# A change to a kernel

A Trainium2 kernel in raw Bass. Each change is traced through the code before it is run; then its result is given, and at the end why.

## The inputs

From the reference program:

~~~python
D_MODEL = 1024
BATCH = 1
SEQ = 256
DEPTH = 1
HQ_A = 8
HKV_A = 2
DH_A = 64
WINDOW = 128
BLOCK_A = 128
H_B = 4
DK_B = 128
DV_B = 256
GK_RANK = 16
GATE_NORMALIZER = 16.0
CHUNK_B = 64
SUB_B = 16
D_FF = 2816
CONV_W = 3
EPS = 1e-6
QA_W = HQ_A * DH_A
KVA_W = HKV_A * DH_A
QKB_W = H_B * DK_B
VB_W = H_B * DV_B
SPLITS = (QA_W, KVA_W, KVA_W, QKB_W, QKB_W, VB_W, VB_W, GK_RANK, D_MODEL, D_MODEL)
IN_W = QA_W + 2 * KVA_W + 2 * QKB_W + 2 * VB_W + GK_RANK + 2 * D_MODEL
DEPTH_2 = 2
N_EVEN = (DEPTH_2 + 1) // 2
N_ODD = DEPTH_2 // 2
POOL_WINDOWS = (2, 4, 8, 16)
POOL_GROUPS = len(POOL_WINDOWS)
POOL_GROUP_DIM = D_MODEL // POOL_GROUPS
SSM_EXPAND = 2
SSM_D_INNER = SSM_EXPAND * D_MODEL
SSM_HEAD_DIM = 64
SSM_N_HEADS = SSM_D_INNER // SSM_HEAD_DIM
SSM_N_GROUPS = 8
SSM_HEADS_PER_GROUP = SSM_N_HEADS // SSM_N_GROUPS
SSM_D_STATE = 128
SSM_CONV = 4
SSM_CHUNK = 128
SSM_BC_DIM = SSM_N_GROUPS * SSM_D_STATE
SSM_CONV_DIM = SSM_D_INNER + 2 * SSM_BC_DIM
N_EXPERTS = 8
def setup_inputs(seed=0):
    out = dict(first_inputs(seed))
    for name, value in second_inputs(seed + 1).items():
        if name != "x":
            out[name + "_2"] = value
    return out
def setup_inputs(seed=0):
    import zlib
    import numpy as np
    out = dict(_drawn_inputs(seed))
    spreads = {}
    factors = {'q_norm_g': 2.897, 'k_norm_g': 3.176, 'sinks': 9.761, 'conv_b': 2.866}
    for name, (base, spread) in spreads.items():
        noise = np.random.default_rng([zlib.crc32(name.encode()), seed]).standard_normal(out[name].shape)
        drawn = base * np.exp(spread * noise) if base else spread * noise
        out[name] = jnp.asarray(drawn.astype(out[name].dtype))
    for name, factor in factors.items():
        out[name] = (out[name] * factor).astype(out[name].dtype)
    return out
~~~

## The kernel

This version passes the check below. Parts that the changes do not touch are left out, as marked.

~~~python
import concourse.bass as bass
from concourse import mybir
from contextlib import ExitStack
F32 = mybir.dt.float32
F32R = mybir.dt.float32r
BF16 = mybir.dt.bfloat16
I32 = mybir.dt.int32
ALU = mybir.AluOpType
ACT = mybir.ActivationFunctionType
AX = mybir.AxisListType
P = 128
S = 256
T = S // P
D = 1024
DC = D // P
EPS, SSM_EPS = 1e-6, 1e-5
QA, KVA, QKB, VB, GKR = 512, 128, 512, 1024, 16
DH, HKV, GQ = 64, 2, 4
HB, DKB, DVB = 4, 128, 256
# ... lines 20 to 34 left out
NE, FE = 8, 3584
MAX_TASKS = NE + (2 * S - NE) // P
UC = 2048
RAW, SPL = 6, 3
WB = 512
def schedule():
    first, at = {}, 0
    for name, n in (("in", 24), ("wa", 2), ("wb", 4), ("wo", 4), ("ffn0", 33), ("pool", 1), ("ffn1", 33),
                    ("dt", 1), ("xbc", 16), ("z", 8), ("sout", 8), ("moe", 0)):
        first[name] = at
        at += n
    return first
UNIT = schedule()
# ... lines 48 to 59 left out
def bcast(ap, axis, n):
    a = ap.unsqueeze(axis)
    shape = list(a.shape)
    shape[axis] = n
    return a.to_broadcast(shape)
def block_kernel(nc, I, out, stop="all"):
    ctx = ExitStack()
    with ctx:
        def sb(name, shape, dt=F32):
            return ctx.enter_context(nc.sbuf_tensor(name, shape, dt))
        def sem(name):
            return ctx.enter_context(nc.semaphore(name))
        def rows(w):
            return w.rearrange("(k p) n -> p k n", p=P)
# ... lines 74 to 84 left out
        x_v = I["x"][0].rearrange("(t p) d -> p t d", p=P)
# ... lines 86 to 92 left out
        a1_hi = nc.alloc_sbuf_tensor_at("a1_hi", [P, DC, S], F32R, offset=A1_AT)
        a1_lo = nc.alloc_sbuf_tensor_at("a1_lo", [P, DC, S], F32R, offset=A1_AT + 4 * DC * S)
# ... lines 95 to 97 left out
        vec = sb("vec", [P, 3 * P])
# ... lines 99 to 104 left out
        wr = sb("wr", [P, DC, NE])
        tasks = sb("tasks", [1, 16], I32)
        ident, upper, lower, ones = (cst[:, k * P:(k + 1) * P] for k in range(4))
        amask = cst[:, 4 * P:6 * P]
        iota_row, iota_col = cst[:, 6 * P:7 * P], cst[:, 7 * P:7 * P + 1]
        wgk = sm[0:GKR, 0:8, :].rearrange("p a b -> p (a b)")
        sinks, dt_bias, a_log, d_skip = rowv[:, 0:8], rowv[:, 8:40], rowv[:, 40:72], rowv[:, 72:104]
        ss, sd, rstd = stat[:, 0:2], stat[:, 2:4], stat[:, 4:6]
        def region(at, *dims):
            n = 1
            for d in dims:
                n *= d
            v = arena[:, at:at + n]
            if len(dims) == 2:
                v = v.rearrange("p (a b) -> p a b", a=dims[0])
            if len(dims) == 3:
                v = v.rearrange("p (a b c) -> p a b c", a=dims[0], b=dims[1])
            return v
        V_MIX, V_FFN, V_CB, V_CW, V_BGK, V_G2, V_QG, V_KG, VA_N = 0, 8, 16, 38, 104, 108, 110, 111, 112
        V_POOL, V_DENSE, V_SSD, V_MOE, V_GN, V_SCB = (P + n for n in (0, 8, 16, 24, 32, 48))
        VB_N = 80
        V_SCW = 2 * P
        TMP = 11808
# ... lines 128 to 140 stand in the diff
        tile_done = sem("tile_done")
        N_CONST = 10 + 4 * 7
        class Chain:
            def __init__(self, eng, name, rounds=0, per=0):
                self.eng, self.sem, self.n, self.base, self.per = eng, sem(name), 0, rounds, per
            def link(self, ins):
                self.n += 1
                ins.then_inc(self.sem, 1)
                self.eng.wait_ge(self.sem, self.base * self.per + self.n)
# ... lines 150 to 154 left out
        PHASES = ["mix", "ffn0", "pool", "ffn1", "ssd", "all"]
        level = PHASES.index(stop)
        UPD = {"mix": 4, "ffn0": 8, "pool": 12, "ffn1": 16, "ssd": 20}
        def used(u, rounds=0):
            return RAW * rounds + u + 1
        def load(sp, u, src, rounds=0, part=None):
            if u >= RAW:
                sp.wait_ge(lo_done, RAW * rounds + u - RAW + 1)
            k, n = src.shape[-2], src.shape[-1]
            dst = raw[:, u % RAW, 0:k * n].rearrange("p (k n) -> p k n", k=k) if part is None else part
            return sp.dma_start(dst, src).then_inc(raw_full[u % RAW], 16)
        LAST = [UNIT["ffn0"], UNIT["pool"], UNIT["ffn1"], UNIT["dt"], UNIT["moe"], UNIT["moe"] + 1000][level]
        def split_hi(act, u, rounds=0):
            if u >= LAST:
                return
            act.wait_ge(raw_full[u % RAW], 16 * rounds + 16 * (u // RAW + 1))
            if u >= SPL:
                act.wait_ge(unit_used, RAW * rounds + u - SPL + 1)
            for part in (slice(0, UC // 2), slice(UC // 2, UC)):
                nc.scalar.activation(w_hi[:, u % SPL, part], raw[:, u % RAW, part], ACT.Copy).then_inc(hi_done, 1)
        def split_lo(dve, u, rounds=0):
            if u >= LAST:
                return
            for n, part in enumerate((slice(0, UC // 2), slice(UC // 2, UC))):
                dve.wait_ge(hi_done, 2 * RAW * rounds + 2 * u + n + 1)
                last = nc.vector.tensor_tensor(w_lo[:, u % SPL, part], raw[:, u % RAW, part],
                                               w_hi[:, u % SPL, part].bitcast(F32), ALU.subtract)
            last.then_inc(lo_done, 1)
# ... lines 183 to 186 left out
        def mm_rows(pe, u, banks, rounds=0, n=WB, halves=(0, 1), turn=None, middle=None):
            for half in halves:
                pe.wait_ge(lo_done, RAW * rounds + u + half + 1)
                slot = (u + half) % SPL
                for k in range(4):
# ... lines 192 to 194 left out
                    for t in range(T):
                        cols = slice(k * n, (k + 1) * n)
                        last = mm3(banks[t][:, 0:n], a0_hi[:, kc, t * P:(t + 1) * P], a0_lo[:, kc, t * P:(t + 1) * P],
# ... lines 198 to 201 left out
        def mm_cols(pe, u, outs, rounds=0, n=WB, turn=None):
            for half in range(2):
                pe.wait_ge(lo_done, RAW * rounds + u + half + 1)
                slot = (u + half) % SPL
                for k in range(4):
                    kc = 4 * half + k
                    if turn:
                        pe.wait_ge(turn_lo, 2 * TURN[turn] + kc + 1)
                    for f in range(n // P):
                        cols = slice(k * n + f * P, k * n + (f + 1) * P)
# ... lines 212 to 222 stand in the diff
                        mm = mm3(banks[2 * t + half][:, :], lh, ll, w_hi[:, slot, cols], w_lo[:, slot, cols],
                                 first and k == 0, last_one and k == nk - 1)
            mm.then_inc(unit_used, 1)
        def mm_down_last(pe, u, src_hi, src_lo, banks, nk=2):
            pe.wait_ge(lo_done, u + 1)
            slot = u % SPL
            for t in range(T):
                for k in range(nk):
                    lh, ll = src_hi[:, k, t * P:(t + 1) * P], src_lo[:, k, t * P:(t + 1) * P]
                    for half in range(2):
                        cols = slice(k * D + half * 512, k * D + (half + 1) * 512)
                        mm = mm3(banks[2 * t + half][:, :], lh, ll, w_hi[:, slot, cols], w_lo[:, slot, cols],
                                 False, k == nk - 1)
                mm.then_inc(unit_used if t else tile_done, 1)
        def sqrt_table(act):
            nc.scalar.activation(stat[:, 6:7], ident[:, 0:1], ACT.Sqrt)
        NORMS = ["mix", "ffn0", "pool", "ffn1", "ssd", "moe", "final"]
# ... lines 240 to 249 stand in the diff
                nc.scalar.activation(sd[:, t:t + 1], ss[:, t:t + 1], ACT.Sqrt, scale=1.0 / D, bias=EPS).then_inc(sq_sum, 1)
        def norm_dve(dve, name, chain):
            n = NORMS.index(name)
# ... lines 253 to 257 left out
        TURN_BANK = {"mix": 2, "ffn0": 2, "ffn1": 2, "ssd": 2, "pooled": 0, "yb": 4, "y": 0, "moe": 0}
# ... lines 259 to 261 left out
        def turn_norm_pe(pe, name, done):
            for t in range(T):
                pe.wait_ge(h_ready, T * NORMS.index(name) + t + 1)
                for b in range(4):
                    for c in (b, b + 4):
                        last = nc.tensor.transpose(turn_at(name, c)[:, t * P:(t + 1) * P], h[:, t, c * P:(c + 1) * P], ident)
                    if t == T - 1:
                        last.then_inc(done, 1)
        def turn_gain_pe(pe, name, src, chunks):
# ... lines 271 to 279 left out
        def turn_act(act, name, dst_hi, chunks, bank=0):
            for b in range(chunks // 2):
                act.wait_ge(turned, TURN[name] + b + 1)
                nc.scalar.activation(dst_hi(2 * b, 2), ps[bank + b][:, :].rearrange("p (c s) -> p c s", c=2),
                                     ACT.Copy).then_inc(turn_hi, 2)
        def turn_gain_act(act, name, dst_hi, chunks, gain):
            for c in range(chunks):
# ... lines 287 to 291 left out
                nc.scalar.activation(dst_hi(c, 1), turn_at(name, c), ACT.Copy, scale=vec[:, g:g + 1]).then_inc(turn_hi, 1)
# ... lines 293 to 322 left out
        def tiles(v):
# ... lines 324 to 370 left out
        at_ss, at_sd, at_n, at_T, at_c = (sem("at_" + k) for k in ("ss", "sd", "n", "T", "c"))
        at_sc, at_m, at_e, at_pt, at_pc, at_o, at_y = (sem("at_" + k) for k in ("sc", "m", "e", "pt", "pc", "o", "y"))
        gl_T, gl_c, gl_g, gl_y, gl_l, gl_b = (sem("gl_" + k) for k in ("T", "c", "g", "y", "l", "b"))
        gl_d, gl_e, gl_p, gl_a, gl_m = (sem("gl_" + k) for k in ("d", "e", "p", "a", "m"))
        gl_i, gl_x, gl_k, gl_kT, gl_kc, gl_s, gl_sc, gl_o, gl_ss, gl_sd, gl_r, gl_on, gl_yb = (
            sem("gl_" + k) for k in ("i", "x", "k", "kT", "kc", "s", "sc", "o", "ss", "sd", "r", "on", "yb"))
        br_g, br_a, br_m = sem("br_g"), sem("br_a"), sem("br_m")
        f_one, f_tap, f_conv, f_silu, f_mult, f_hi, f_lo, f_vec = (
            sem("f_" + k) for k in ("one", "tap", "conv", "silu", "mult", "hi", "lo", "vec"))
        pl_band, pl_ready = sem("pl_band"), sem("pl_ready")
        fin_done = sem("fin_done")
        sd_y, sd_l, sd_dta, sd_acs, sd_te, sd_ex = (sem("sd_" + k) for k in ("y", "l", "dta", "acs", "te", "ex"))
        c_vec, c_tap, c_one, c_two, c_conv, c_silu = (sem("c_" + k) for k in ("vec", "tap", "one", "two", "conv", "silu"))
        xt_ps, xt_act, xt_dve, zs_done = sem("xt_ps"), sem("xt_act"), sem("xt_dve"), sem("zs_done")
        st_skip, st_xd, st_seg, st_ex, st_cb, st_w, st_y, st_s, st_sc, st_acc = (
            sem("st_" + k) for k in ("skip", "xd", "seg", "ex", "cb", "w", "y", "s", "sc", "acc"))
        sy_gated, sy_done = sem("sy_gated"), sem("sy_done")
        r_T, r_h, r_lg, r_m, r_e, r_g, r_rank, r_tab, r_diag, r_bc = (
            sem("r_" + k) for k in ("T", "h", "lg", "m", "e", "g", "rank", "tab", "diag", "bc"))
        m_pk, m_gather, m_ahi, m_alo, m_silu, m_mult, m_tr, m_phi, m_plo, m_y_done, m_scat = (
            sem("m_" + k) for k in ("p", "gather", "ahi", "alo", "silu", "mult", "tr", "phi", "plo", "y", "scat"))
        m_yhi, m_gates = sem("m_yhi"), sem("m_gates")
        up_tail = sem("up_tail")
        pool_in = sem("pool_in")
        @block.gpsimd
        def _(pool):
            n = [0]
            def link(ins):
                n[0] += 1
                ins.then_inc(s_const, 1)
                pool.wait_ge(s_const, n[0])
# ... lines 402 to 438 left out
            if level >= PHASES.index("pool"):
                pool.wait_ge(x_new, UPD["mix"])
                K = Chain(pool, "band_chain")
                for g in range(4):
                    w = 2 << g
                    first, across, second = (p_band[:, g, k * P:(k + 1) * P] for k in range(3))
# ... lines 445 to 455 left out
                pool.dma_start(p_scale, I["pool_scale_2"].to_broadcast([P, D])).then_inc(pool_in, 16)
            if level >= 4:
# ... lines 458 to 461 left out
                pool.wait_ge(s_rowv, 64)
# ... lines 463 to 476 left out
            if level >= PHASES.index("all"):
                pool.wait_ge(x_new, UPD["ssd"])
                pool.dma_start(fin_w, I["final_norm_w_2"].unsqueeze(0).to_broadcast([P, D])).then_inc(pool_in, 16)
# ... lines 480 to 485 left out
                with pool.Fori(0, n_tasks) as i:
                    L.again(i, 3)
                    pool.wait_ge(x_new, 4 * i + UPD["ssd"])
                    nc.gpsimd.tensor_tensor(slots, slots, m_128.to_broadcast([P, 2 * T]), ALU.subtract)
# ... lines 490 to 502 left out
                                                       ALU.is_equal)
                    L.link(last)
                    nc.gpsimd.tensor_tensor(m_p, m_p, m_pt, ALU.add).then_inc(m_pk, 1)
# ... lines 506 to 516 stand in the diff
            def ffn(f):
                u0 = UNIT[f"ffn{f}"]
                gate, up, down = ffn_gate_v[f], ffn_up_v[f], ffn_down_v[f]
                def two(u, src, cols, rounds=0):
                    for half in range(2):
                        load(sp, u + half, src[:, 4 * half:4 * half + 4, cols], rounds)
                two(u0, gate, slice(0, WB))
                two(u0 + 2, up, slice(0, WB))
                with sp.Fori(0, 4) as i:
                    two(u0 + 4, gate, bass.ds(i * WB + WB, WB), i)
                    for half in range(2):
                        load(sp, u0 + 6 + half, down[:, bass.ds(4 * i + 2 * half, 2), :], i)
                    two(u0 + 8, up, bass.ds(i * WB + WB, WB), i)
                views = [raw[:, (u0 + 28 + half) % RAW, :].rearrange("p (k n) -> p k n", k=4) for half in range(2)]
                for half in range(2):
                    sp.wait_ge(lo_done, u0 + 28 + half - RAW + 1)
                    sp.dma_start(views[half][:, :, 256:512], up[:, 4 * half:4 * half + 4, 5 * WB:FF]
                                 ).then_inc(up_tail, 16)
                sp.wait_ge(up_tail, 32 * (f + 1))
                for half in range(2):
                    load(sp, u0 + 28 + half, gate[:, 4 * half:4 * half + 4, 5 * WB:FF],
                         part=views[half][:, :, 0:256])
                for k in range(3):
                    load(sp, u0 + 30 + k, down[:, 16 + 2 * k:18 + 2 * k, :])
# ... lines 541 to 564 left out
            if level >= 5:
                M0 = UNIT["moe"]
                sp.wait_ge(r_tab, 1)
                n_tasks = sp.value_load(tasks[0:1, 15:16], min_val=1, max_val=MAX_TASKS)
                def moe_load(u, src, rounds):
                    sp.wait_ge(lo_done, RAW * rounds + (M0 + u - RAW + 1))
                    sp.dma_start(raw[:, (M0 + u) % RAW, :].rearrange("p (k n) -> p k n", k=src.shape[-2]),
                                 src).then_inc(raw_full[(M0 + u) % RAW], 16)
                with sp.Fori(0, n_tasks) as i:
                    e = sp.value_load(tasks[0:1, bass.ds(i, 1)], min_val=0, max_val=NE - 1)
                    def two(u, src, cols, rounds):
                        for half in range(2):
                            moe_load(u + half, src[:, bass.ds(e, 1), 4 * half:4 * half + 4, cols]
# ... lines 578 to 584 left out
                    with sp.Fori(1, 7) as j:
# ... lines 586 to 590 left out
            if level < 5:
                sp.wait_ge(x_new, 4 * (level + 1))
                sp.dma_start(out_v, x[:, :, :]).then_inc(s_out, 16)
            else:
                sp.wait_ge(fin_done, 1)
                sp.dma_start(out_v, fin_o).then_inc(s_out, 16)
            sp.wait_ge(s_out, 16)
# ... lines 598 to 638 stand in the diff
                    g = V_QG if c < 4 else V_KG
                    last = nc.scalar.activation(at_qkT[:, c, :], ps[4 + c // 2][:, (c % 2) * S:(c % 2 + 1) * S], ACT.Copy,
                                                scale=vec[:, g:g + 1])
# ... lines 642 to 651 left out
            def at_copy_weights(step):
                act.wait_ge(at_pt, step + 1)
                for k in range(at_width(step) // P):
                    last = nc.scalar.activation(at_s[step][:, k * 512:(k + 1) * 512], ps[AT_BANKS[step][k]][:, :], ACT.Copy)
                last.then_inc(at_pc, 1)
            def gl_copy_lr():
                act.wait_ge(gl_T, 1)
                nc.scalar.activation(g_lrT[0:GKR, :, :], ps[7][0:GKR, 0:S].rearrange("p (t i) -> p t i", t=T),
                                     ACT.Copy).then_inc(gl_c, 1)
            def gl_copy_turned(k):
                act.wait_ge(gl_T, 2 + k)
                src = ps[7][:, :].rearrange("p (h i) -> p h i", h=HB)
# ... lines 664 to 680 left out
            def gl_copy_kd():
                act.wait_ge(gl_kT, 1)
                nc.scalar.activation(g_kdT, ps[6][:, :].rearrange("p (h i) -> p h i", h=HB), ACT.Copy).then_inc(gl_kc, 1)
            def gl_copy_state():
                act.wait_ge(gl_s, 1)
                for k in range(2):
                    last = nc.scalar.activation(g_s0[:, 2 * k:2 * k + 2, :],
                                                ps[6 + k][:, :].rearrange("p (h e) -> p h e", h=2), ACT.Copy)
# ... lines 689 to 696 left out
                nc.scalar.activation(stat[:, 28 + 4 * t:32 + 4 * t], stat[:, 8 + 4 * t:12 + 4 * t], ACT.Sqrt,
                                     scale=1.0 / DVB, bias=EPS).then_inc(gl_sd, 1)
            for w in range(24):
# ... lines 700 to 706 stand in the diff
                if w == 5:
                    at_copy_turned()
                if w == 8:
# ... lines 710 to 736 left out
                if w == 21:
                    gl_copy_state()
                    act.wait_ge(z_dve, 8)
# ... lines 740 to 743 left out
                if w % 2:
# ... lines 745 to 747 left out
                    nc.scalar.activation(z[:, 0, cols], ps[2 * (i % 2)][:, 0:cols.stop - cols.start],
                                         ACT.Copy).then_inc(z_act, 1)
# ... lines 750 to 753 left out
            act.wait_ge(z_dve, 12)
            act.wait_ge(z_act, 12)
# ... lines 756 to 763 left out
            def ffn(f):
# ... lines 765 to 774 left out
                def step(us, rounds, gate_unit, i, nf=4, dst=0, hi=True):
# ... lines 776 to 794 left out
                    nc.scalar.activation(a1_hi[:, dst:dst + nf, :], f_p[:, 0:nf, :], ACT.Copy).then_inc(f_hi, 1)
# ... lines 796 to 809 left out
            if level >= 4:
# ... lines 811 to 843 left out
                for r in range(0, 10, 2):
                    act.wait_ge(xt_ps, r + 1)
                    nc.scalar.activation(xt_dst(r), ps[r % 4][:, :], ACT.Copy).then_inc(xt_act, 1)
# ... lines 847 to 853 left out
                for k in range(2 * NG):
# ... lines 855 to 864 left out
                    if k % 2 == 0:
                        act.wait_ge(st_s, k // 2 + 1)
                        nc.scalar.activation(s_st, ps[6][:, 0:256].rearrange("p (r e) -> p r e", r=HPG),
                                             ACT.Copy).then_inc(st_sc, 1)
# ... lines 869 to 875 left out
            if level >= 5:
# ... lines 877 to 899 left out
                def product_hi(n, at=0):
                    act.wait_ge(m_tr, n + 1)
                    nc.scalar.activation(a1_hi[:, at:at + 4, 0:P], ps[0][:, :].rearrange("p (c s) -> p c s", c=4),
                                         ACT.Copy).then_inc(m_phi, 1)
# ... lines 904 to 912 left out
                def task_hi(i, more):
# ... lines 914 to 925 left out
                    if more:
                        split_hi(act, M0, n + 1)
                        split_hi(act, M0 + 1, n + 1)
                    act.wait_ge(m_gates, i + 1)
                    act.wait_ge(unit_used, RAW * n + (M0 + 6))
                    for k in range(2):
                        nc.scalar.activation(y_hi[:, 4 * k:4 * k + 4, :], ps[4 + k][:, :].rearrange("p (c s) -> p c s", c=4),
                                             ACT.Copy, scale=m_gate).then_inc(m_yhi, 1)
                def first_silu(n):
                    split_hi(act, M0 + 2, n)
                    split_hi(act, M0 + 3, n)
                    act.wait_ge(unit_used, used(M0 + 1, n))
                    silu()
                    split_hi(act, M0 + 4, n)
                    split_hi(act, M0 + 5, n)
# ... lines 941 to 948 left out
                norm_act(act, "final", C)
        @block.vector
        def _(dve):
# ... lines 952 to 961 stand in the diff
                for t in range(T):
                    r = stat[:, 28 + 10 * t:38 + 10 * t]
                    for j in range(HKV):
                        nc.vector.tensor_tensor(at_qn[:, t, 0:QA].rearrange("p (c j d) -> p j c d", j=HKV, d=DH)[:, j],
                                                z[:, t, j * S:(j + 1) * S].rearrange("p (c d) -> p c d", d=DH),
                                                bcast(r[:, 4 * j:4 * j + 4], 2, DH), ALU.mult)
                    last = nc.vector.tensor_tensor(at_qn[:, t, QA:640].rearrange("p (j d) -> p j d", d=DH),
                                                   z[:, t, C_KA:C_VA].rearrange("p (j d) -> p j d", d=DH),
                                                   bcast(r[:, 8:10], 2, DH), ALU.mult)
# ... lines 971 to 986 left out
            def at_divide(t):
# ... lines 988 to 991 left out
                nc.vector.tensor_tensor(ya[:, t, :].rearrange("p (h d) -> p h d", d=DH),
                                        ps[AT_OUT][:, :].rearrange("p (h d) -> p h d", d=DH),
                                        bcast(rs, 2, DH), ALU.mult).then_inc(at_y, 1)
            def at_squares():
                dve.wait_ge(z_act, 2)
                dve.wait_ge(z_dve, 2)
                dve.wait_ge(s_rowv, 64)
                C.link(nc.vector.tensor_tensor(at_sq, z[:, :, 0:640], z[:, :, 0:640], ALU.mult))
                nc.vector.tensor_reduce(stat[:, 8:28].rearrange("p (t h) -> p t h", t=T),
                                        at_sq.rearrange("p t (h d) -> p t h d", d=DH), AX.X, ALU.add).then_inc(at_ss, 1)
# ... lines 1002 to 1018 left out
            def gl_diag(t):
                dve.wait_ge(gl_a, t + 1)
                nc.vector.tensor_tensor(g_acc[:, t], ps[7][:, :].rearrange("p (h i) -> p h i", h=HB),
                                        bcast(ident, 1, HB), ALU.mult).then_inc(gl_m, 1)
# ... lines 1023 to 1033 left out
            def gl_norm(t):
                dve.wait_ge(gl_sd, t + 1)
                r = stat[:, 28 + 4 * t:32 + 4 * t]
                C.link(nc.vector.reciprocal(r, r))
                for k in range(2):
                    last = (nc.vector.tensor_tensor(
                        g_o[:, t, k * 512:(k + 1) * 512].rearrange("p (h e) -> p h e", h=2),
                        ps[4 + 2 * t + k][:, :].rearrange("p (h e) -> p h e", h=2),
                        bcast(r[:, 2 * k:2 * k + 2], 2, DVB), ALU.mult))
                C.link(last)
                dve.wait_ge(gl_r, 1)
                nc.vector.tensor_tensor(g_o[:, t], g_o[:, t], z[:, t, C_RB:C_RB + VB], ALU.mult).then_inc(gl_yb, 1)
            for w in range(24):
# ... lines 1047 to 1052 left out
                    gl_diag(0)
                if 13 <= w < 20:
                    gl_take(2 * m - 2)
                split_lo(dve, u0 + w + 2)
# ... lines 1057 to 1062 stand in the diff
                    at_maximum(0)
                    at_maximum(1)
                if w == 10:
                    at_divide(0)
# ... lines 1067 to 1083 left out
                    nc.vector.tensor_tensor(g_kd, g_k[:, 0], g_kd, ALU.mult)
                    nc.vector.tensor_tensor(g_qs, g_q[:, 1], g_qs, ALU.mult).then_inc(gl_k, 1)
                if w == 20:
# ... lines 1087 to 1099 stand in the diff
                split_lo(dve, u0 + u)
            dve.wait_ge(br_g, 1)
            dve.wait_ge(unit_used, used(u0 + 1))
# ... lines 1103 to 1108 left out
            for u in range(4, 8):
                split_lo(dve, u0 + u)
            dve.wait_ge(br_a, 1)
            dve.wait_ge(br_g, 2)
            for t in range(T):
                if t == 0:
                    dve.wait_ge(tile_done, 1)
                else:
                    dve.wait_ge(unit_used, used(UNIT["wb"] + 3))
# ... lines 1118 to 1136 left out
            def pool_tables():
                dve.wait_ge(s_const, N_CONST)
# ... lines 1139 to 1146 left out
            def ffn(f):
# ... lines 1148 to 1151 left out
                def step(us, rounds, up_unit, i, nf=4, dst=0):
                    if f == 0:
                        for w in range(CONV_W):
                            nc.vector.tensor_copy(taps[:, w, 0:nf], vec[:, bass.ds(i * 4 + (V_CW + w * FFC), nf)])
                        nc.vector.tensor_copy(taps[:, 4, 0:nf], vec[:, bass.ds(i * 4 + V_CB, nf)]).then_inc(f_vec, 1)
# ... lines 1157 to 1184 left out
                    nc.vector.tensor_tensor(a1_lo[:, dst:dst + nf, :], f_p[:, 0:nf, :],
                                            a1_hi[:, dst:dst + nf, :].bitcast(F32), ALU.subtract).then_inc(f_lo, 1)
# ... lines 1187 to 1197 left out
            if level >= 2:
# ... lines 1199 to 1202 left out
                for t in range(T):
                    if t == 0:
                        dve.wait_ge(tile_done, 4)
                    else:
                        dve.wait_ge(unit_used, used(UNIT["pool"]))
# ... lines 1208 to 1214 left out
            if level >= 4:
# ... lines 1216 to 1220 left out
                nc.vector.tensor_tensor(lgt.rearrange("p (t h) -> p t h", t=T),
                                        ps[6][:, 0:T * NH].rearrange("p (t h) -> p t h", t=T),
                                        bcast(dt_bias, 1, T), ALU.add).then_inc(sd_y, 1)
# ... lines 1224 to 1229 left out
                def block_taps(blk):
                    for w in range(SCONV):
                        nc.vector.tensor_copy(taps[:, w, 0:4], vec[:, bass.ds(blk * 4 + (V_SCW + w * XBCC), 4)])
                    nc.vector.tensor_copy(taps[:, 4, 0:4], vec[:, bass.ds(blk * 4 + V_SCB, 4)]).then_inc(c_vec, 1)
# ... lines 1234 to 1306 left out
            if level >= 5:
# ... lines 1308 to 1386 left out
                def product_lo(n, at=0):
                    dve.wait_ge(m_phi, n + 1)
                    nc.vector.tensor_tensor(a1_lo[:, at:at + 4, 0:P], ps[0][:, :].rearrange("p (c s) -> p c s", c=4),
                                            a1_hi[:, at:at + 4, 0:P].bitcast(F32), ALU.subtract).then_inc(m_plo, 1)
# ... lines 1391 to 1437 left out
                for u in range(2, 6):
                    split_lo(dve, M0 + u)
                product(0, used(M0 + 3))
                with dve.Fori(0, n_last) as i:
                    task_lo(i, True)
                    n = 7 * i + 7
                    for u in range(2):
                        split_lo(dve, M0 + u, n)
                    result_lo(i)
                    for u in range(2, 5):
                        split_lo(dve, M0 + u, n)
                    scatter_add(i)
                    split_lo(dve, M0 + 5, n)
# ... lines 1451 to 1456 left out
                for t in range(T):
                    last = nc.vector.scalar_tensor_tensor(fin_o[:, t, :], x[:, t, :], rstd[:, t:t + 1], fin_w,
                                                          ALU.mult, ALU.mult)
# ... lines 1460 to 1470 stand in the diff
                pe.wait_ge(at_n, 1)
                pe.wait_ge(z_act, 2)
                pe.wait_ge(z_dve, 2)
                for c in range(5):
                    for t in range(T):
                        at = (c % 2) * S + t * P
                        last = nc.tensor.transpose(ps[4 + c // 2][:, at:at + P], at_qn[:, t, c * P:(c + 1) * P], ident)
                last.then_inc(at_T, 1)
            def at_scores(step):
                t, j, w = step // 2, step % 2, at_width(step)
                rowsj = slice(j * DH, (j + 1) * DH)
# ... lines 1482 to 1511 left out
            def gl_turn_lr():
                pe.wait_ge(z_act, 3)
                pe.wait_ge(z_dve, 3)
# ... lines 1515 to 1517 left out
            def gl_gate(k):
                if k == 0:
                    pe.wait_ge(gl_c, 1)
                    pe.wait_ge(s_small, 32)
# ... lines 1522 to 1527 left out
            def gl_turn(k):
# ... lines 1529 to 1533 left out
                pe.wait_ge(z_act, 4 + kk)
                pe.wait_ge(z_dve, 4 + kk)
# ... lines 1536 to 1563 left out
            def gl_turn_kd():
                pe.wait_ge(gl_k, 1)
                for hh in range(HB):
                    last = nc.tensor.transpose(ps[6][:, hh * P:(hh + 1) * P], g_kd[:, hh, :], ident)
                last.then_inc(gl_kT, 1)
            def gl_state():
                pe.wait_ge(gl_kc, 1)
                pe.wait_ge(gl_m, T * LEVELS + 2)
                pe.wait_ge(z_act, 7)
                pe.wait_ge(z_dve, 7)
# ... lines 1574 to 1577 left out
            def gl_out(t):
# ... lines 1579 to 1582 left out
                for hh in range(HB):
                    o = ps[4 + 2 * t + hh // 2][:, (hh % 2) * DVB:(hh % 2 + 1) * DVB]
                    last = nc.tensor.matmul(o, g_acc[:, t, hh, :], z[:, t, C_VB + hh * DVB:C_VB + (hh + 1) * DVB],
                                            start=True, stop=(t == 0))
                    if t:
# ... lines 1588 to 1593 stand in the diff
                    gl_turn(0)
                if w == 9:
                    gl_turn(1)
# ... lines 1597 to 1601 left out
                    gl_level(2 * (w - 13) + 1)
                if w == 20:
                    gl_turn_kd()
# ... lines 1605 to 1612 stand in the diff
                    at_scores(1)
                if w == 7:
                    gl_gate(1)
# ... lines 1616 to 1642 left out
            for w in range(24):
                i = w // 2
                cols = block_cols(i)
                if w % 2 == 0 and i >= 2:
                    pe.wait_ge(z_act, i - 1)
                    pe.wait_ge(z_dve, i - 1)
# ... lines 1649 to 1658 stand in the diff
            pe.wait_ge(turn_lo, 2 * (TURN["yb"] + 4))
            for k in range(3):
                mm_down(pe, UNIT["wb"] + k, a0_hi[:, 2 * k:2 * k + 2], a0_lo[:, 2 * k:2 * k + 2], ps[4:8], k == 0, False)
            mm_down_last(pe, UNIT["wb"] + 3, a0_hi[:, 6:8], a0_lo[:, 6:8], ps[4:8])
            pe.wait_ge(br_a, 1)
            for t in range(T):
                for half in range(2):
                    pe.wait_ge(br_m, 2 * t + half + 1)
                    for b in (2 * half, 2 * half + 1):
                        for c in (2 * b, 2 * b + 1):
                            at = (c % 2) * S + t * P
                            last = nc.tensor.transpose(ps[b][:, at:at + P], merged[:, t, c * P:(c + 1) * P], ident)
                        if t == T - 1:
                            last.then_inc(turned, 1)
            for k in range(4):
                pe.wait_ge(turn_lo, 2 * (TURN["merged"] + k + 1))
                at = slice(2 * k, 2 * k + 2)
                if k < 3:
                    mm_down(pe, UNIT["wo"] + k, a1_hi[:, at], a1_lo[:, at], ps[4:8], k == 0, False)
                else:
                    mm_down_last(pe, UNIT["wo"] + k, a1_hi[:, at], a1_lo[:, at], ps[4:8])
# ... lines 1680 to 1949 left out
~~~

## The check

Each version is built for the chip and then run in the instruction-level simulator with its race detector on. The run must end, and the outputs must be finite and agree with the reference within bounds. A version can fail by a data race, a semaphore race, a deadlock, NaN or inf, wrong values, a read of memory that it has not written, or a refusal by the build. The simulator fills memory that was never written with NaN and refuses most reads of bytes that still belong to an earlier tile. The race detector takes semaphore waits and drains, with what follows from them, as order. Queue order serves between TensorE's matmuls and transposes, except in the row-tile case below; on another engine it does not order a compute instruction's write after an earlier compute instruction's read, whatever the distance. It also counts as data races, when nothing orders them, two engines on one PSUM bank and 32-partition quadrant, reads included; two matmuls from different row tiles of one tiling mode into one bank and quadrant; and two Pool instructions in which different Q7 cores both read or both write the same 16 partitions, the cores being counted from each operand's start partition. A wait on an engine's compute instruction covers its earlier compute instructions. Most reads of SBUF or PSUM bytes last written under another tensor's name are refused, padding included.

## Change 1, to the kernel above

~~~diff
--- before.py
+++ after.py
@@ -128,13 +128,14 @@
         z = region(0, T, IN_W)
         h = region(TMP, T, D)
         junk = region(TMP + T * D, D)
-        vrow = region(0, 3, P)
+        vrow = region(TMP + 3072, 3, P)
         ps = [ctx.enter_context(nc.psum_tensor(f"ps{b}", [P, 512], F32)) for b in range(8)]
         raw_full = [sem(f"raw_full{k}") for k in range(RAW)]
         hi_done, lo_done, unit_used = sem("hi_done"), sem("lo_done"), sem("unit_used")
-        s_x, s_vrow, s_rowv, s_small = sem("s_x"), sem("s_vrow"), sem("s_rowv"), sem("s_small")
+        s_vrow, s_rowv, s_small = sem("s_vrow"), sem("s_rowv"), sem("s_small")
         s_const, s_out = sem("s_const"), sem("s_out")
         s_vecT, s_vec = sem("s_vecT"), sem("s_vec")
+        s_mixrow, s_x = sem("s_mixrow"), [sem(f"s_x{t}") for t in range(T)]
         x_new, sq_sum, h_ready = sem("x_new"), sem("sq_sum"), sem("h_ready")
         turned, turn_hi, turn_lo = sem("turned"), sem("turn_hi"), sem("turn_lo")
         z_act, z_dve = sem("z_act"), sem("z_dve")
@@ -212,11 +213,13 @@
                         last = mm3(outs[f], w_hi[:, slot, cols], w_lo[:, slot, cols], a0_hi[:, kc, :], a0_lo[:, kc, :],
                                    kc == 0 and f % 2 == 0, kc == DC - 1)
                 last.then_inc(unit_used, 1)
-        def mm_down(pe, u, src_hi, src_lo, banks, first, last_one, rounds=0, tiles=T, nk=2):
+        def mm_down(pe, u, src_hi, src_lo, banks, first, last_one, rounds=0, tiles=T, nk=2, second_tile=None):
             pe.wait_ge(lo_done, RAW * rounds + u + 1)
             slot = u % SPL
             for k in range(nk):
                 for t in range(tiles):
+                    if second_tile and k == 0 and t == 1:
+                        second_tile()
                     lh, ll = src_hi[:, k, t * P:(t + 1) * P], src_lo[:, k, t * P:(t + 1) * P]
                     for half in range(2):
                         cols = slice(k * D + half * 512, k * D + (half + 1) * 512)
@@ -240,10 +243,11 @@
         def norm_act(act, name, chain):
             n = NORMS.index(name)
             if name == "mix":
-                act.wait_ge(s_x, 16)
-            else:
-                sqrt_table(act)
+                act.wait_ge(s_const, 4)
+            sqrt_table(act)
             for t in range(T):
+                if name == "mix":
+                    act.wait_ge(s_x[t], 16)
                 if name not in ("mix", "final"):
                     act.wait_ge(x_new, 4 * n - 2 + 2 * t)
                 chain.link(nc.scalar.activation(junk, x[:, t, :], ACT.Square, accum_out=ss[:, t:t + 1]))
@@ -506,11 +510,40 @@
                     L.close()
         @block.sync
         def _(sp):
-            sp.dma_start(x[:, :, :], x_v).then_inc(s_x, 16)
+            sp.dma_start(vrow[0:8, 0, :], I["ln_mix_g"][0].rearrange("(c p) -> c p", p=P)).then_inc(s_mixrow, 16)
+            for t in range(T):
+                sp.dma_start(x[:, t, :], x_v[:, t, :]).then_inc(s_x[t], 16)
+            def row(group, at, src):
+                sp.dma_start(vrow[at:at + src.shape[0], group, :], src).then_inc(s_vrow, 16)
+            def as_rows(v):
+                return v.rearrange("(c p) -> c p", p=P)
+            def small_loads():
+                row(0, V_FFN, as_rows(I["ln_ffn_g"][0]))
+                row(0, V_CB, as_rows(I["conv_b"][0]))
+                row(0, V_CW, I["conv_w"][0].rearrange("w (c p) -> (w c) p", p=P))
+                row(0, V_BGK, as_rows(I["b_gk"][0]))
+                row(0, V_G2, as_rows(I["gla_norm_g"][0]))
+                for at, name in ((V_QG, "q_norm_g"), (V_KG, "k_norm_g")):
+                    for half in range(2):
+                        sp.dma_start(vrow[at:at + 1, 0, half * DH:(half + 1) * DH], I[name]).then_inc(s_vrow, 16)
+                row(1, V_POOL - P, as_rows(I["pool_norm_w_2"][0]))
+                row(1, V_DENSE - P, as_rows(I["dense_norm_w_2"][0]))
+                row(1, V_SSD - P, as_rows(I["ssd_norm_w_2"][0]))
+                row(1, V_MOE - P, as_rows(I["moe_norm_w_2"][0]))
+                row(1, V_GN - P, as_rows(I["ssd_gate_norm_w_2"][0]))
+                row(1, V_SCB - P, as_rows(I["ssd_conv_b_2"][0]))
+                row(2, 0, I["ssd_conv_w_2"][0].rearrange("w (c p) -> (w c) p", p=P))
+                for dst, name in ((sinks, "sinks"), (dt_bias, "ssd_dt_bias_2"), (a_log, "ssd_a_log_2"),
+                                  (d_skip, "ssd_d_2")):
+                    sp.dma_start(dst, I[name].to_broadcast([P, dst.shape[1]])).then_inc(s_rowv, 16)
+                sp.dma_start(wgk, I["w_gk_up"][0]).then_inc(s_small, 16)
+                sp.dma_start(wr[:, :, :], rows(I["moe_w_router_2"][0])).then_inc(s_small, 16)
             u0 = UNIT["in"]
             for i in range(12):
                 for half in range(2):
                     load(sp, u0 + 2 * i + half, w_in_v[:, 4 * half:4 * half + 4, block_cols(i)])
+                if i == 1:
+                    small_loads()
             for name, src, n in (("wa", wa_v, 2), ("wb", wb_v, 4), ("wo", wo_v, 4)):
                 for k in range(n):
                     load(sp, UNIT[name] + k, src[:, 2 * k:2 * k + 2, :])
@@ -598,41 +631,19 @@
         @block.scalar
         def _(act):
             C = Chain(act, "act_chain")
-            def row(group, at, src):
-                act.dma_start(vrow[at:at + src.shape[0], group, :], src).then_inc(s_vrow, 16)
-            def as_rows(v):
-                return v.rearrange("(c p) -> c p", p=P)
-            row(0, V_MIX, as_rows(I["ln_mix_g"][0]))
-            row(0, V_FFN, as_rows(I["ln_ffn_g"][0]))
-            row(0, V_CB, as_rows(I["conv_b"][0]))
-            row(0, V_CW, I["conv_w"][0].rearrange("w (c p) -> (w c) p", p=P))
-            row(0, V_BGK, as_rows(I["b_gk"][0]))
-            row(0, V_G2, as_rows(I["gla_norm_g"][0]))
-            for at, name in ((V_QG, "q_norm_g"), (V_KG, "k_norm_g")):
-                for half in range(2):
-                    act.dma_start(vrow[at:at + 1, 0, half * DH:(half + 1) * DH], I[name]).then_inc(s_vrow, 16)
-            row(1, V_POOL - P, as_rows(I["pool_norm_w_2"][0]))
-            row(1, V_DENSE - P, as_rows(I["dense_norm_w_2"][0]))
-            row(1, V_SSD - P, as_rows(I["ssd_norm_w_2"][0]))
-            row(1, V_MOE - P, as_rows(I["moe_norm_w_2"][0]))
-            row(1, V_GN - P, as_rows(I["ssd_gate_norm_w_2"][0]))
-            row(1, V_SCB - P, as_rows(I["ssd_conv_b_2"][0]))
-            row(2, 0, I["ssd_conv_w_2"][0].rearrange("w (c p) -> (w c) p", p=P))
-            for dst, name in ((sinks, "sinks"), (dt_bias, "ssd_dt_bias_2"), (a_log, "ssd_a_log_2"),
-                              (d_skip, "ssd_d_2")):
-                act.dma_start(dst, I[name].to_broadcast([P, dst.shape[1]])).then_inc(s_rowv, 16)
-            act.dma_start(wr[:, :, :], rows(I["moe_w_router_2"][0])).then_inc(s_small, 16)
-            act.dma_start(wgk, I["w_gk_up"][0]).then_inc(s_small, 16)
             norm_act(act, "mix", C)
             act.wait_ge(s_vecT, 1)
-            nc.scalar.activation(vec[:, 0:VA_N], ps[7][:, 0:VA_N], ACT.Copy)
-            nc.scalar.activation(vec[:, P:P + VB_N], ps[7][:, P:P + VB_N], ACT.Copy)
-            nc.scalar.activation(vec[:, 2 * P:3 * P], ps[7][:, 2 * P:3 * P], ACT.Copy).then_inc(s_vec, 1)
+            nc.scalar.activation(vec[:, 0:8], ps[7][:, 0:8], ACT.Copy).then_inc(s_vec, 1)
+            split_hi(act, UNIT["in"])
             act.wait_ge(s_vec, 1)
             turn_gain_act(act, "mix", chunks_of(a0_hi), DC, lambda c: V_MIX + c)
+            def copy_vectors():
+                act.wait_ge(s_vecT, 2)
+                nc.scalar.activation(vec[:, 8:VA_N], ps[7][:, 8:VA_N], ACT.Copy)
+                nc.scalar.activation(vec[:, P:P + VB_N], ps[7][:, P:P + VB_N], ACT.Copy)
+                nc.scalar.activation(vec[:, 2 * P:3 * P], ps[7][:, 2 * P:3 * P], ACT.Copy).then_inc(s_vec, 1)
             u0 = UNIT["in"]
-            for u in range(2):
-                split_hi(act, u0 + u)
+            split_hi(act, u0 + 1)
             def at_copy_turned():
                 act.wait_ge(at_T, 1)
                 for c in range(5):
@@ -700,7 +711,10 @@
                 if w == 7:
                     gl_copy_lr()
                 split_hi(act, u0 + w + 2)
+                if w == 2:
+                    copy_vectors()
                 if w == 4:
+                    act.wait_ge(s_vec, 2)
                     act.wait_ge(at_ss, 1)
                     nc.scalar.activation(stat[:, 28:48], stat[:, 8:28], ACT.Sqrt, scale=1.0 / DH, bias=EPS).then_inc(at_sd, 1)
                     C.link(nc.scalar.mul(vec[:, V_QG:V_QG + 1], vec[:, V_QG:V_QG + 1], DH ** -0.5))
@@ -952,10 +966,10 @@
             C = Chain(dve, "dve_chain")
             norm_dve(dve, "mix", C)
             dve.wait_ge(s_vec, 1)
+            split_lo(dve, UNIT["in"])
             turn_gain_dve(dve, "mix", chunks_of(a0_hi), chunks_of(a0_lo), DC, lambda c: V_MIX + c)
             u0 = UNIT["in"]
-            for u in range(2):
-                split_lo(dve, u0 + u)
+            split_lo(dve, u0 + 1)
             def at_norm():
                 dve.wait_ge(at_sd, 1)
                 C.link(nc.vector.reciprocal(stat[:, 28:48], stat[:, 28:48]))
@@ -1057,6 +1071,7 @@
                 if w == 4:
                     at_norm()
                 if w == 7:
+                    dve.wait_ge(s_vec, 2)
                     gl_bias(0)
                     dve.wait_ge(at_n, 1)
                     C.link(nc.vector.tensor_scalar(at_nsink, sinks, -1.0, None, ALU.mult))
@@ -1087,13 +1102,13 @@
                     turn_dve(dve, "ya", chunks_of(a1_hi), chunks_of(a1_lo), 4, 4)
                 if w == 22:
                     gl_norm(0)
-                if w == 23:
-                    gl_norm(1)
                 if w % 2:
                     i = w // 2
                     cols = block_cols(i)
                     dve.wait_ge(unit_used, used(u0 + w))
                     nc.vector.tensor_copy(z[:, 1, cols], ps[2 * (i % 2) + 1][:, 0:cols.stop - cols.start]).then_inc(z_dve, 1)
+                if w == 23:
+                    gl_norm(1)
             turn_gain_dve(dve, "yb", chunks_of(a0_hi), chunks_of(a0_lo), DC, lambda c: V_G2 + c % 2)
             u0 = UNIT["wa"]
             for u in range(2, 4):
@@ -1460,11 +1475,16 @@
                 last.then_inc(fin_done, 1)
         @block.tensor
         def _(pe):
-            pe.wait_ge(s_const, N_CONST)
-            pe.wait_ge(s_vrow, 16 * 17)
-            nc.tensor.transpose(ps[7][:, 0:VA_N], vrow[0:VA_N, 0, :], ident[0:VA_N, 0:VA_N])
-            nc.tensor.transpose(ps[7][:, P:P + VB_N], vrow[0:VB_N, 1, :], ident[0:VB_N, 0:VB_N])
-            nc.tensor.transpose(ps[7][:, 2 * P:3 * P], vrow[:, 2, :], ident).then_inc(s_vecT, 1)
+            pe.wait_ge(s_const, 4)
+            pe.wait_ge(s_mixrow, 16)
+            nc.tensor.transpose(ps[7][:, 0:8], vrow[0:8, 0, :], ident[0:8, 0:8]).then_inc(s_vecT, 1)
+            def turn_vectors():
+                pe.wait_ge(s_const, N_CONST)
+                pe.wait_ge(s_vrow, 16 * 16)
+                pe.wait_ge(s_vec, 1)
+                nc.tensor.transpose(ps[7][:, 0:VA_N], vrow[0:VA_N, 0, :], ident[0:VA_N, 0:VA_N])
+                nc.tensor.transpose(ps[7][:, P:P + VB_N], vrow[0:VB_N, 1, :], ident[0:VB_N, 0:VB_N])
+                nc.tensor.transpose(ps[7][:, 2 * P:3 * P], vrow[:, 2, :], ident).then_inc(s_vecT, 1)
             turn_norm_pe(pe, "mix", turned)
             u0 = UNIT["in"]
             def at_turn():
@@ -1588,6 +1608,8 @@
                         last = nc.tensor.matmul(o, g_qs[:, hh, :], g_s0[:, hh, :], start=False, stop=True)
                 last.then_inc(gl_o, 1)
             def in_middle(w):
+                if w == 5:
+                    at_turn()
                 if w == 7:
                     gl_gate(0)
                 if w == 8:
@@ -1605,8 +1627,8 @@
                 if w == 21:
                     gl_out(0)
             def at_end(w):
-                if w == 4:
-                    at_turn()
+                if w == 1:
+                    turn_vectors()
                 if w == 6:
                     gl_turn_lr()
                     at_scores(0)
@@ -1649,10 +1671,14 @@
                 mm_rows(pe, u0 + 2 * i, ps[2 * (i % 2):2 * (i % 2) + 2], 0, cols.stop - cols.start, (w % 2,),
                         "mix" if i == 0 else None, lambda: in_middle(w))
                 at_end(w)
-            pe.wait_ge(z_act, 12)
-            pe.wait_ge(z_dve, 12)
+            def last_block_out():
+                pe.wait_ge(z_act, 12)
+                pe.wait_ge(z_dve, 12)
+            pe.wait_ge(z_act, 11)
+            pe.wait_ge(z_dve, 11)
             for k in range(2):
-                mm_down(pe, UNIT["wa"] + k, a1_hi[:, 2 * k:2 * k + 2], a1_lo[:, 2 * k:2 * k + 2], ps[0:4], k == 0, k == 1)
+                mm_down(pe, UNIT["wa"] + k, a1_hi[:, 2 * k:2 * k + 2], a1_lo[:, 2 * k:2 * k + 2], ps[0:4], k == 0, k == 1,
+                        second_tile=last_block_out if k == 0 else None)
                 if k == 0:
                     pe.wait_ge(gl_yb, T)
                     turn_gain_pe(pe, "yb", g_o, DC)
~~~

### Trace

1. Hunks in order.
- `vrow` moves to `region(TMP + 3072, 3, P)`. `s_x` becomes one semaphore per tile and `s_mixrow` is new.
- `mm_down` gains a `second_tile` callback.
- `norm_act` for "mix" waits `s_const` 4, runs `sqrt_table`, and waits `s_x[t]` per tile.
- SP issues the mix row, both x tiles and, after unit 3, all the small loads.
- ACT loses those DMAs, copies `vec` 0:8 first and the rest in `copy_vectors` at w=2, and does unit 0's split earlier. It waits `s_vec` 2 at w=4.
- DVE does unit 0's split earlier, waits `s_vec` 2 at w=7, and runs `gl_norm(1)` after the last z copy.
- PE transposes 8 columns first and the rest in `turn_vectors` at the end of w=1. `at_turn` goes into the middle of w=5. The wait for z block 12 moves into `wa` unit 0, before tile 1.

2. Space for `vrow`. `IN_W` = 512+256+1024+2048+16+2048 = 5904, and two tiles are 11808 = `TMP`. `h` covers 11808..13855, `junk` 13856..14879, and `vrow` 14880..15263. It is disjoint from z, h and junk. The old place at 0 would now meet the z copy of block 0. The arena's length and its later regions are left out. Could such a region be written while PE still reads `vrow`? `at_squares` waits `z_act` 2 and `z_dve` 2. Those copies follow unit 3's use, and `turn_vectors` stands before unit 2 on PE. That wait covers the transposes, so attention scratch that begins there is ordered.

3. DMA counts. `s_vrow`: five rows (FFN, CB, CW, BGK, G2), four half rows, six in group 1 and one in group 2 make 16, matching `16 * 16`. The mix row has its own 16. `s_rowv` gets 4 × 16 = 64, and `s_small` gets 32, which `gl_gate` awaits. Group 0 rows: 0:8 mix, 8:16, 16:38, 38:104 (66 rows), 104:108, 108:110, 110, 111. All 112 are written. Group 1: 4 × 8 + 16 + 32 = 80. Group 2: 4 × 32 = 128. No transpose reads an unwritten row.

4. SP order. Units 0..3 need no wait, nor do the small loads, nor units 4 and 5. Unit 6 is the first with a `lo_done` wait, at 1. No cycle can arise between the small loads and `turn_vectors`. Each x tile has its own semaphore, so a partial completion of one cannot pass for the other; the Trainium skill's DMA page names that hazard for two DMAs sharing one semaphore.

5. `s_const` 4. `sqrt_table` reads `ident[:, 0:1]` on ACT, and PE's first transpose reads `ident[0:8, 0:8]`, as does `turn_norm_pe` with the whole of it. Is `ident` finished at the fourth Pool link? `link` increments and waits one at a time, so 4 means exactly the first four linked instructions. What they write is in the left-out lines 402 to 438, so this stays unproved. No printed line contradicts it.

6. `ps[7]` and `vec`. PE writes columns 0:8 and `s_vecT` goes to 1. ACT copies them and `s_vec` goes to 1. `turn_vectors` waits `s_vec` 1 before rewriting the bank, so ACT's read is over. Its three transposes go to columns 0:112, 128:208 and 256:384, and `s_vecT` goes to 2. ACT copies 8:112, 128:208 and 256:384, and `s_vec` goes to 2. The slice 0:8 is not rewritten in `vec`, so the gain reads by DVE and ACT meet no write. The next printed writer of `ps[7]`, `gl_turn_lr` at the end of w=6, waits `z_act` 3. ACT increments that at w=5, behind `copy_vectors`.

7. Are the vector values there for their readers? At w=4 ACT waits `s_vec` 2 before scaling `V_QG`. At w=7 DVE waits it before `gl_bias`. Both counters are raised by a single engine in order, and the second raise depends on the first having been consumed by PE. No other increment can satisfy these waits.

8. Progress at w=2. ACT's `split_hi` of unit 4 needs `unit_used` 2, then `copy_vectors` needs `s_vecT` 2 from PE at the end of w=1. PE reaches that after units 0 and 1, whose splits are already issued on both engines before w=2. Units 2 and 3 were split at w=0 and w=1, so nothing circular forms.

9. Early split of unit 0. ACT waits `raw_full[0]` 16 and DVE waits `hi_done` 1 and 2; both precede the turn of "mix". The increments keep the order unit 0, unit 1. PE's transposes for "mix" wait only on `h_ready`, which DVE raises before its split.

10. `at_turn` mid w=5. It needs `at_n` 1, given by DVE at w=4 after `at_sd`, and `z_act` 2, `z_dve` 2 from w=3. At w=5 ACT's split of unit 7 needs `unit_used` 5, meaning units 0..4, already done before PE stands in unit 5. Then `at_copy_turned` awaits `at_T`. DVE at w=4 needs nothing of unit 5. The transposes go to banks 4, 5 and 6 while block 2 accumulates in banks 0 and 1, so no accumulation bits are shared. The split of `mm_rows` around `middle` is in left-out lines, but either place is reached after unit 4.

11. `wa` on banks 0..3. Block 10 sits in banks 0 and 1, block 11 in banks 2 and 3. Tile 0 writes `banks[0]` and `banks[1]` after both z counts reach 11: drained. Before k=0, t=1, `last_block_out` waits 12 for both, then banks 2 and 3 are written. For k=1 everything has drained. `second_tile` runs exactly once, as only the k == 0 call passes it.

12. What did the old wait at 12 also cover? Operand `a1_lo` of "ya": DVE writes it before w=22, and `mm_down` waits `lo_done` for unit 24, raised at w=22 by DVE. That closes it, and the hi half is behind it through the lo computation.

13. `gl_norm(1)` now follows `z_dve` 12, so that count no longer covers its reads of banks 6 and 7. Does PE overwrite them? `turn_gain_pe` "yb" uses banks 4..7, but behind `pe.wait_ge(gl_yb, T)`, which is raised by the last instruction of `gl_norm(1)`, itself behind a chained read. ACT after `z_dve` 12 runs in left-out lines 756 to 763. The printed waits `br_g` suggest gate work on z; overlap with `C_RB` or `g_o` cannot be shown. For progress, the z copy waits only unit 23's use and `gl_norm(1)` waits `gl_sd` 2; no printed line makes either depend on the later one.

14. Weighing. The riskiest new accesses are the `ident` reads at `s_const` 4 and the rewrite of `ps[7]`. The second is closed by `pe.wait_ge(s_vec, 1)`, and the banks of the last block by `last_block_out`. The first rests on Pool's unseen first four links, and a smaller remainder rests on ACT's unseen work after w=23. Every printed count and order agrees, so the forecast is that the version passes.

Verdict before the run: it passes the check (chance of passing: 80 in 100).

### Result

The version passed the check. It also gave the right result on a Trainium2 chip.

## Why change 1 passed

A near version failed with a semaphore race:

~~~text
SemaphoreRace: Activation (I-887) waits for semaphore $109 s_x >= 16, which can be met by SP (I-381) (incremented it to 16) and also by SP (I-382) (incremented it to 32): on hardware the wait may pass after either.
~~~

From that version to this one:

~~~diff
--- before.py
+++ after.py
@@ -133,8 +133,8 @@
         raw_full = [sem(f"raw_full{k}") for k in range(RAW)]
         hi_done, lo_done, unit_used = sem("hi_done"), sem("lo_done"), sem("unit_used")
-        s_x, s_vrow, s_rowv, s_small = sem("s_x"), sem("s_vrow"), sem("s_rowv"), sem("s_small")
+        s_vrow, s_rowv, s_small = sem("s_vrow"), sem("s_rowv"), sem("s_small")
         s_const, s_out = sem("s_const"), sem("s_out")
         s_vecT, s_vec = sem("s_vecT"), sem("s_vec")
-        s_mixrow = sem("s_mixrow")
+        s_mixrow, s_x = sem("s_mixrow"), [sem(f"s_x{t}") for t in range(T)]
         x_new, sq_sum, h_ready = sem("x_new"), sem("sq_sum"), sem("h_ready")
         turned, turn_hi, turn_lo = sem("turned"), sem("turn_hi"), sem("turn_lo")
@@ -248,5 +248,5 @@
             for t in range(T):
                 if name == "mix":
-                    act.wait_ge(s_x, 16 * (t + 1))
+                    act.wait_ge(s_x[t], 16)
                 if name not in ("mix", "final"):
                     act.wait_ge(x_new, 4 * n - 2 + 2 * t)
@@ -513,5 +513,5 @@
             sp.dma_start(vrow[0:8, 0, :], I["ln_mix_g"][0].rearrange("(c p) -> c p", p=P)).then_inc(s_mixrow, 16)
             for t in range(T):
-                sp.dma_start(x[:, t, :], x_v[:, t, :]).then_inc(s_x, 16)
+                sp.dma_start(x[:, t, :], x_v[:, t, :]).then_inc(s_x[t], 16)
             def row(group, at, src):
                 sp.dma_start(vrow[at:at + src.shape[0], group, :], src).then_inc(s_vrow, 16)
~~~

The place where the change could most easily have broken is the load of `x`, now two DMAs issued back to back from SP: `sp.dma_start(x[:, t, :], x_v[:, t, :]).then_inc(s_x[t], 16)`. ACT reads tile 0 before tile 1 need have landed, so its wait must mean tile 0 and nothing else. `act.wait_ge(s_x[t], 16)` does that: each semaphore gets one increment of 16, from one DMA.

The near version had both DMAs raise one `s_x` and waited `16 * (t + 1)`. Its message names that pair: Activation I-887 waits for `s_x >= 16`, which SP I-381 (to 16) and SP I-382 (to 32) can both meet. Nothing between the two issues orders them. The rule is in the message, and the Trainium skill's DMA page gives the chip's reason: up to 16 engines finish a DMA independently, so with two DMAs in flight on one semaphore, the second's early increments can fill the first's count while part of tile 0 is still stale.

The shared counts of the moved small loads, `s_vrow`, `s_rowv` and `s_small`, are awaited in the printed lines only at their totals: 16 × 16, 64 and 32. No partial value is trusted there.

The trace in hindsight. Step 4 decided it: "Each x tile has its own semaphore", with the skill page's hazard named. Step 14 ranked two other accesses as riskiest and left this one out.

Step 7 is right that "No other increment can satisfy these waits", but the reason "raised by a single engine" would not suffice by itself for DMAs: the near version's `s_x` was raised by SP alone and still raced. Both raises of `s_vec` are on ACT's compute instructions, which complete in order; PE's `pe.wait_ge(s_vec, 1)` before the second raise, which the step also gives, orders them as well, so it stands.

The recounted totals agree: 16 row DMAs, `TMP` 11808, `vrow` at 14880. Steps 2, 5, 10 and 13 rested on left-out lines; the pass settles for the simulator `ident` at `s_const` 4 and the later `gl_norm(1)`.

To carry over. When one DMA is split into several issued without a wait between them, check that each wait for a part has its own semaphore, since a partial count on a shared one does not say which part landed.
